# A change to a kernel

A Trainium2 kernel in Tile. Each change is traced through the code before it is run; then its result is given, and at the end why.

## The inputs

From the reference program:

~~~python
D_MODEL = 1024
BATCH = 1
SEQ = 256
DEPTH = 2
GRID_W = 64
CTX_LEN = 256
EPS = 1e-6
N_Q_HEADS = 8
N_KV_HEADS = 2
HEAD_DIM = 64
Q_PER_KV = N_Q_HEADS // N_KV_HEADS
ATTN_WIDTH = N_Q_HEADS * HEAD_DIM
KV_WIDTH = N_KV_HEADS * HEAD_DIM
Q_BLOCK = 128
ROPE_THETA = 10000.0
POOL_WINDOWS = (2, 4, 8, 16)
POOL_GROUP = 128
POOL_WIDTH = POOL_GROUP * len(POOL_WINDOWS)
SG_GROUPS = 4
SG_GROUP_WIDTH = 128
SG_CHUNK = 128
SG_WIDTH = SG_GROUPS * SG_GROUP_WIDTH
CONV_WIDTH = 512
CONV_K = 3
EVEN_IN = ATTN_WIDTH + 2 * KV_WIDTH + POOL_WIDTH
ODD_IN = 2 * SG_WIDTH + 3 * CONV_WIDTH
MIX_WIDTH = ATTN_WIDTH + POOL_WIDTH
N_GROUPS = 4
EXPERTS_PER_GROUP = 4
N_EXPERTS = N_GROUPS * EXPERTS_PER_GROUP
TOP_K = 2
D_EXPERT = 256
ROPE_THETA_2 = 500000.0
NEG_INF = -1e30
NORM_EPS = 1e-6
POS_OFFSET_MAX = 512
PARTIAL_ROT = HEAD_DIM // 4
N_BRANCH = 4
BRANCH_W = 4 * HEAD_DIM
D_FF = 4 * D_MODEL
MLA_HEADS = 4
MLA_NOPE = 64
MLA_ROPE = 32
MLA_V = 64
MLA_Q_LORA = 256
MLA_KV_LORA = 128
def setup_inputs(seed=0):
    out = dict(first_inputs(seed))
    for name, value in second_inputs(seed + 1).items():
        if name != "x":
            out[name + "_2"] = value
    return out
def setup_inputs(seed=0):
    import zlib
    import numpy as np
    out = dict(_drawn_inputs(seed))
    spreads = {}
    factors = {'q_gain': 6.211,
     'k_gain': 5.76,
     'sg_gain': 2.795,
     'router_g_b': 8.0,
     'router_e_b': 8.0,
     'norm1_g_2': 2.725,
     'mla_q_norm_g_2': 8.0,
     'mla_kv_norm_g_2': 8.0,
     'fox_f_bias_2': 3.177,
     'final_g_2': 2.725}
    for name, (base, spread) in spreads.items():
        noise = np.random.default_rng([zlib.crc32(name.encode()), seed]).standard_normal(out[name].shape)
        drawn = base * np.exp(spread * noise) if base else spread * noise
        out[name] = __import__('jax').numpy.asarray(drawn.astype(out[name].dtype))
    for name, factor in factors.items():
        out[name] = (out[name] * factor).astype(out[name].dtype)
    return out
~~~

## The kernel

This version passes the check below. Parts that the changes do not touch are left out, as marked.

~~~python
from contextlib import ExitStack
import numpy as np
import concourse.bass as bass
import concourse.tile as tile
from concourse import mybir
from concourse.bass import ds
from concourse._compat import with_exitstack
F32 = mybir.dt.float32
F32R = mybir.dt.float32r
BF16 = mybir.dt.bfloat16
I32 = mybir.dt.int32
AF = mybir.ActivationFunctionType
# ... lines 13 to 15 left out
D = 1024
S = 256
NK = 8
EPS = 1e-6
NEG = -1.0e30
CAP = 64
# ... lines 22 to 25 left out
CT = {}
def _lay(table, sizes):
    at = 0
    for name, n in sizes:
        table[name] = (at, n)
        at += n
    return at
NPF = _lay(PF, [("c", 8), ("cc", 8), ("mod_b0", 48), ("mod_b1", 48), ("n1g", 16), ("n2g", 16),
                ("pool_scale", 4), ("sg_gain", 4), ("conv", 12), ("n1g2", 16), ("n2g2", 16),
                ("fing", 8), ("qng", 4), ("kvng", 2)])
NPB = _lay(PB, [("qg", 64), ("kg", 64), ("sg_b", 512), ("rb0", 20), ("rb1", 20),
                ])
NCT = _lay(CT, [("ident", 128), ("ones", 128), ("tri", 512), ("inv", 56), ("cmask", 32),
                ("fb", 8)])
C1T = {}
NC1 = _lay(C1T, [("stri", 128), ("sel", 2), ("cos2d", 128), ("sin2d", 128), ("slot", 64), ("first", 4)])
NCB = 128 + 128 + 30 + 512
def build(tc, I, O, stop=None, probe=None):
    nc = tc.nc
    V, A, G, T = nc.vector, nc.scalar, nc.gpsimd, nc.tensor
    es = ExitStack()
    with es:
        const = es.enter_context(tc.tile_pool(name="const", bufs=1))
        ring = es.enter_context(tc.tile_pool(name="ring", bufs=4))
        stage = es.enter_context(tc.tile_pool(name="stage", bufs=1))
        psum = es.enter_context(tc.tile_pool(name="psum", bufs=1, space=PSUM))
        def acc(name="acc"):
            return psum.tile([128, 512], F32, name=name, tag="acc", bufs=2)
        def ops(name="ops"):
            return psum.tile([128, 512], F32, name=name, tag="O", bufs=1)
        def sps(name="sps"):
            return psum.tile([128, 512], F32, name=name, tag="S", bufs=3)
        def tps(name="tps"):
            return psum.tile([128, 512], F32, name=name, tag="T", bufs=2)
        def P(name, ap):
            if probe:
                probe(name, ap)
        cst = const.tile([128, NCT], F32, name="cst")
        pf = const.tile([128, NPF], F32, name="pf")
        cb = const.tile([128, NCB], BF16, name="cb")
# ... lines 66 to 72 stand in the diff
                return cst1[:, a:a + n]
            a, n = CT[name]
            return cst[:, a:a + n]
        def F(name):
            a, n = PF[name]
# ... lines 78 to 100 stand in the diff
        def chunk(name, j, n=2048):
            t = slot_tile()
            nc.sync.dma_start(t[:, :n], I[name][j])
            return t
        def split(src, hi, lo):
            A.copy(hi, src)
            V.tensor_sub(lo, src, hi.bitcast(F32))
        stages = [stage]
        sturn = [0]
        def chunk2(name, j, n=1024):
            t = chunk(name, j, 2 * n)
            out = []
            for i in range(2):
# ... lines 114 to 119 left out
                out.append((hi, lo))
# ... lines 121 to 125 left out
        def mm3(out, ws, xs, first, last, skip=False):
# ... lines 127 to 129 left out
        def pair(shape, name, pool, bufs=1):
            return (pool.tile(shape, F32R, name=name + "h", tag=name + "h", bufs=bufs),
                    pool.tile(shape, F32R, name=name + "l", tag=name + "l", bufs=bufs))
        def token_linear(name, j0, a, done, ncol=512, alloc=acc):
            blocks = (0, 1)
            pss = {b: alloc("tm") for b in blocks}
            nh = 2048 // ncol
            for k in range(NK):
                if k % nh == 0:
                    w = chunk2(name, j0 + k // nh)
                kk = k % nh
                ww = pick(w[kk // (nh // 2)], lambda z: z[:, ncol * (kk % (nh // 2)):ncol * (kk % (nh // 2)) + ncol])
                for b in blocks:
                    for n, aa in enumerate(a):
                        at = pick(aa, lambda z: z[:, k, 128 * b:128 * b + 128])
                        ps = pss[b][:, n * ncol:n * ncol + ncol]
                        first = k == 0 and n == 0
                        T.matmul(ps, at[0], ww[0], start=first, stop=False, skip_group_check=True)
                        T.matmul(ps, at[1], ww[0], start=False, stop=False, skip_group_check=True)
                        T.matmul(ps, at[0], ww[1], start=False, stop=k == NK - 1, skip_group_check=True)
            for b in blocks:
                done(b, pss[b])
        def feature_linear(name, j, a):
            w = chunk2(name, j)
            ps = acc("fm")
            for mm in range(2):
                for k in range(NK):
# ... lines 157 to 180 stand in the diff
                A.activation(out[0][:, k], f, AF.Identity, bias=shift[:, k:k + 1])
                V.scalar_tensor_tensor(out[1][:, k], f, shift[:, k:k + 1], out[0][:, k].bitcast(F32),
                                       op0=ALU.add, op1=ALU.subtract)
        cpad = c1.tile([128, NK, 32], F32, name="cpad")
        V.memset(cpad, 0.0)
        A.activation(cpad[:, :, 0], F("c"), AF.Silu)
        A.activation(cpad[:, :, 1], F("cc"), AF.Silu)
        mods = [c1.tile([128, 48, 2], F32, name=f"mod{i}") for i in range(2)]
        selm = C("sel")
        def mod_block(layer, j, small):
            ps = acc("mps")
            for h in range(2):
                w = chunk(f"mod{layer}", 2 * j + h).rearrange("p (k n) -> p k n", k=4)
                for k in range(4):
                    T.matmul(ps[32 * k:32 * k + 32, :], cpad[:, 4 * h + k, :], w[:, k, :],
                             start=(h == 0), stop=(h == 1), tile_position=(0, 32 * k))
            ms = small.tile([128, 512], F32, name="ms", tag="ms", bufs=2)
            A.copy(ms, ps)
            p2 = acc("m2")
            for q in range(4):
                T.matmul(p2[:, 2 * q:2 * q + 2], ms[:, 128 * q:128 * q + 128], selm,
                         start=True, stop=True)
            b = F(f"mod_b{layer}")[:, 4 * j:4 * j + 4]
            V.tensor_tensor(mods[layer][:, 4 * j:4 * j + 4, :],
                            p2[:, 0:8].rearrange("p (a b) -> p a b", b=2),
                            b.unsqueeze(2).to_broadcast([128, 4, 2]), op=ALU.add)
# ... lines 207 to 213 left out
        def moe(layer, a, work, between):
            small = work
# ... lines 216 to 227 left out
            for b in range(2):
                for q in range(2):
                    tp = tps("atp")
# ... lines 231 to 236 left out
            def t(n, name):
                return small.tile([128, 2, n], F32, name=name, tag=name)
# ... lines 239 to 242 left out
            first = C("first").unsqueeze(1).to_broadcast([128, 2, 4])
# ... lines 244 to 285 left out
            sel, cw = t(16, "sel"), t(16, "cw")
            og4 = og.unsqueeze(3).to_broadcast([128, 2, 4, 4])
            V.tensor_tensor(sel.rearrange("p b (g j) -> p b g j", g=4), og4,
                            sel4.unsqueeze(2).to_broadcast([128, 2, 4, 4]), op=ALU.mult)
            V.tensor_tensor(cw.rearrange("p b (g j) -> p b g j", g=4), og4,
                            w4.unsqueeze(2).to_broadcast([128, 2, 4, 4]), op=ALU.mult)
            rp = tps("rank")
            stri = C("stri")
            T.matmul(rp[:, 0:16], stri, sel[:, 0], start=True, stop=True)
            T.matmul(rp[:, 16:32], stri, sel[:, 1], start=True, stop=False)
            T.matmul(rp[:, 16:32], ones, sel[:, 0], start=False, stop=True)
            T.matmul(rp[:, 32:48], ones, sel[:, 0], start=True, stop=False)
            T.matmul(rp[:, 32:48], ones, sel[:, 1], start=False, stop=True)
            rk = t(16, "rk")
            cn = small.tile([128, 16], F32, name="cn", tag="cn")
            V.scalar_tensor_tensor(rk, sel, 1024.0, rp[:, 0:32].rearrange("p (b n) -> p b n", b=2),
                                   op0=ALU.mult, op1=ALU.add)
            V.tensor_scalar(rk, rk, -1024.0, None, op0=ALU.add)
            V.tensor_copy(cn, rp[:, 32:48])
            P(f"cw{layer}", cw)
# ... lines 306 to 322 stand in the diff
                    for i in range(per):
                        k = per * q + i
                        m = 0
                        for b in range(2):
                            for part in (ah, al):
                                T.matmul(gp_[:, w * i:w * i + w], part[:, b, 128 * k:128 * k + 128],
                                         oh[:, b].rearrange("p e s -> p (e s)"),
                                         start=(m == 0), stop=(m == 3))
                                m += 1
                    (A.copy if q % 2 else V.tensor_copy)(
                        xg[:, per * q:per * q + per].rearrange("p k s -> p (k s)"), gp_)
                return xg
            ys = [sps("y0"), sps("y1"), sps("y2"), tps("y3")]
            def experts(x_, s0, gus, dns, spread, first, last):
                gu = acc("gu")
# ... lines 338 to 346 left out
                sg = small.tile([128, 256], F32, name="sg", tag="sg", bufs=2)
# ... lines 348 to 350 left out
                tp = tps("htp")
# ... lines 352 to 374 left out
                for m in range(NK):
                    for n in range(2):
                        T.matmul(ys[m // 2][:, S * (m % 2):S * (m % 2) + S],
                                 yg[n][:, 128 * m:128 * m + 128], back,
                                 start=(first and m % 2 == 0 and n == 0), stop=last and n == 1,
                                 skip_group_check=True)
# ... lines 381 to 385 left out
            def prepare(q):
                oh, ow = slots(4, rk[:, :, 4 * q:4 * q + 4], cw[:, :, 4 * q:4 * q + 4])
                quarter[q] = gather(oh, 4), ow
            prepare(0)
            for pair_ in range(8):
# ... lines 391 to 393 left out
                xg, ow = quarter[q]
# ... lines 395 to 408 left out
            src, dst = cnt, ov2
            for sh in (1, 2, 4, 8):
                V.tensor_copy(dst[:, 0:sh], src[:, 0:sh])
                V.tensor_tensor(dst[:, sh:], src[:, sh:], src[:, 0:16 - sh], op=ALU.add)
                src, dst = dst, src
# ... lines 414 to 439 left out
            for b in range(2):
                V.tensor_tensor(rks[:, b], picked("pk", rk[:, b].unsqueeze(1).to_broadcast(blk3)), off,
                                op=ALU.add)
                V.tensor_copy(cws_[:, b], picked("pk", cw[:, b].unsqueeze(1).to_broadcast(blk3)))
            ints = small.tile([128, 9], I32, name="ints", tag="ints")
            V.tensor_copy(ints[:, 0:1], cum[:, 15:16])
            V.tensor_copy(ints[:, 1:9], eid)
            def overflow(i, first, last):
# ... lines 448 to 450 left out
                oh, ow = slots(2, rks[:, :, 2 * i:2 * i + 2], cws_[:, :, 2 * i:2 * i + 2])
                xo = gather(oh, 2)
                def dyn(name, idx):
                    t = slot_tile()
                    nc.sync.dma_start(t, I[name][idx].rearrange("o p n -> (o p) n"))
                    return t
                experts(xo, 0, lambda h, e: dyn(f"gu{layer}", ds(eids[e] * 2 + h, 1)),
                        lambda e: dyn(f"dn{layer}", ds(eids[e], 1)),
                        lambda b: ow[:, b].rearrange("p e s -> p (e s)"), first, last)
            over = nc.values_load_multi_w_load_instructions(ints[0:1, 0:1], min_val=0, max_val=8)[1][0]
            with tc.If(over > 0):
                ys = [sps("y0"), sps("y1"), sps("y2"), tps("y3")]
                overflow(0, True, True)
                collect()
                with tc.If(over > 2):
                    ys = [sps("y0"), sps("y1"), sps("y2"), tps("y3")]
                    for i in range(1, 4):
# ... lines 468 to 497 stand in the diff
                V.tensor_reduce(ss, sq, axis=AX.X, op=ALU.add)
# ... lines 499 to 529 stand in the diff
                tp = tps("qtp")
                for j in range(4):
                    T.transpose(tp[:, 128 * j:128 * j + 128],
                                qr[:, b, 2 * j:2 * j + 2].rearrange("p h d -> p (h d)"), ident)
                (A.copy if b else V.tensor_copy)(qT[:, :, 128 * b:128 * b + 128],
# ... lines 535 to 544 stand in the diff
                        T.matmul(sp, qT[64 * g:64 * g + 64, j, 128 * b:128 * b + 128],
                                 kT[64 * g:64 * g + 64, :], start=True, stop=True)
                        mx = wk.tile([128, 3], F32, name="mx", tag="mx", bufs=4)
                        V.tensor_reduce(mx[:, 0:1], sp, axis=AX.X, op=ALU.max)
                        V.tensor_scalar(mx[:, 0:1], mx[:, 0:1], -0.125, None, op0=ALU.mult)
                        pr = wk.tile([128, 512], F32, name="p0", tag="p0", bufs=3)
                        A.activation(pr, sp, AF.Exp, bias=mx[:, 0:1], scale=0.125,
                                     accum_out=mx[:, 1:2])
                        V.reciprocal(mx[:, 2:3], mx[:, 1:2])
                        V.tensor_scalar(pr, pr, mx[:, 2:3], None, op0=ALU.mult)
# ... lines 555 to 588 stand in the diff
                    m = 2 * cj + mm
                    residual(m, ps[:, S * mm:S * mm + S], mods[0][:, 16 + m:17 + m, 0])
        P("h1", xT)
# ... lines 592 to 598 stand in the diff
        if stop == "m0":
            b1.close()
            return
# ... lines 602 to 608 stand in the diff
            sq = wk.tile([128, 8, 128], F32, name="vsq")
            A.activation(sq, vf, AF.Square)
            ss = wk.tile([128, 8], F32, name="vss")
            V.tensor_reduce(ss, sq, axis=AX.X, op=ALU.add)
            A.activation(ss, ss, AF.Sqrt, bias=epst, scale=1.0 / 128)
            V.reciprocal(ss, ss)
            V.tensor_tensor(vf, vf, ss.unsqueeze(2).to_broadcast([128, 8, 128]), op=ALU.mult)
            sgw = wk.tile([128, 4, 128], F32, name="sgw")
            nc.scalar.dma_start(sgw, I["sg_w"])
            sT = wk.tile([128, 4, S], F32, name="sT")
            for g in range(4):
                ps = tps("sgp")
                for b in range(2):
                    T.matmul(ps[:, 128 * b:128 * b + 128], vt[:, b, g], sgw[:, g], start=True, stop=True)
                V.scalar_tensor_tensor(
                    sT[:, g].rearrange("p (b t) -> p b t", b=2),
                    ps[:, :S].rearrange("p (b t) -> p b t", b=2), F("sg_gain")[:, g:g + 1],
                    B("sg_b")[:, 128 * g:128 * g + 128].unsqueeze(1).to_broadcast([128, 2, 128]),
                    op0=ALU.mult, op1=ALU.add)
            mix = pair([128, NK, S], "mix", wk)
# ... lines 629 to 631 left out
            cv = F("conv")
            for part in range(4):
                for cj in range(2):
# ... lines 635 to 637 left out
                    if part in (0, 3):
# ... lines 639 to 641 left out
                        split(f, mix[0][:, o:o + 2], mix[1][:, o:o + 2])
                    elif part == 1:
                        A.copy(hx[:, two], pv)
                    else:
                        V.tensor_tensor(z[:, two], pv, hx[:, two], op=ALU.mult)
                        for m in (2 * cj, 2 * cj + 1):
                            A.activation(zc[:, m], z[:, m], AF.Copy, scale=cv[:, 4 + m:5 + m])
                            V.scalar_tensor_tensor(zc[:, m, 1:S], z[:, m, 0:S - 1], cv[:, m:m + 1],
# ... lines 650 to 656 stand in the diff
                for mm in range(2):
                    m = 2 * cj + mm
                    residual(m, ps[:, S * mm:S * mm + S], mods[1][:, 16 + m:17 + m, 0])
# ... lines 660 to 674 stand in the diff
    V, A, G, T = nc.vector, nc.scalar, nc.gpsimd, nc.tensor
    const, ring, xT = E["const"], E["ring"], E["xT"]
    acc, sps, tps, ops, P, C, F = (E[n] for n in ("acc", "sps", "tps", "ops", "P", "C", "F"))
    ident, identb, causal, cmpm, hsel = (E[n] for n in ("ident", "identb", "causal", "cmpm", "hsel"))
    rms, split, pick, tile_of, mm3, pair = (E[n] for n in ("rms", "split", "pick", "tile_of", "mm3", "pair"))
    chunk2, token_linear, feature_linear = E["chunk2"], E["token_linear"], E["feature_linear"]
    with ExitStack() as es:
        wk = es.enter_context(tc.tile_pool(name="b2", bufs=1))
# ... lines 683 to 685 left out
        nc.scalar.dma_start(posi, I["pos"])
        V.tensor_copy(posf, posi)
        V.tensor_tensor(ang, C("inv").rearrange("p (b n) -> p b n", b=2),
                        posf.unsqueeze(2).to_broadcast([128, 2, 28]), op=ALU.mult)
# ... lines 690 to 711 left out
        def gained(gain):
            hi, lo = pair([128, NK, S], "act", wk)
            for k in range(NK):
                g = gain[:, k:k + 1]
                A.activation(hi[:, k], xT[:, k], AF.Copy, scale=g)
                V.scalar_tensor_tensor(lo[:, k], xT[:, k], g, hi[:, k].bitcast(F32), op0=ALU.mult,
# ... lines 718 to 726 stand in the diff
        stage_b = es.enter_context(tc.tile_pool(name="stage_b", bufs=1))
        E["stages"].append(stage_b)
        fxp = wk.tile([128, 2, 96], F32, name="fxp")
        G.memset(fxp, 0.0)
# ... lines 731 to 746 stand in the diff
                else:
                    V.tensor_scalar(out, ps, rt[:, b:b + 1], None, op0=ALU.mult)
            zr = at.tile([128, 2, 1088], F32, name="zr", tag="zr")
            zv = at.tile([128, 2, 536], F32, name="zv", tag="zv")
# ... lines 751 to 758 left out
            for j in range(3):
                token_linear(f"tm{l}", 2 * j, (a,), tm_done(j), alloc=sps if j == 1 else acc)
            w = chunk2(f"tr{l}", 0, 352)
            for b in range(2):
                ps = sps("tm")
# ... lines 764 to 770 left out
            def rope(x, nh, a0, half):
# ... lines 772 to 774 left out
                s_ = sinT[:, :, a0:a0 + half].unsqueeze(2).to_broadcast(shape)
# ... lines 776 to 784 left out
            kr = at.tile([128, 2, 32], F32, name="kr", tag="kr")
# ... lines 786 to 802 left out
            for b in range(2):
# ... lines 804 to 808 left out
                tp = tps("qit")
                for i in range(3):
                    src = z[:, 768 + 128 * i:896 + 128 * i] if i < 2 else dup4.rearrange("p a d -> p (a d)")
                    T.transpose(tp[:, 128 * i:128 * i + 128], src, ident)
                A.copy(qiT[:, :, 128 * b:128 * b + 128], tp[:, 0:384].rearrange("p (i t) -> p i t", i=3))
                for q in range(2):
                    tp = tps("qkt")
                    for i in range(4):
                        src = dup[:, i].rearrange("p a d -> p (a d)") if q else z[:, 128 * i:128 * i + 128]
# ... lines 818 to 823 left out
            A.activation(gate, zv[:, :, 512:524], AF.Tanh, scale=0.5)
# ... lines 825 to 827 left out
            V.tensor_tensor(fx, zv[:, :, 524:528],
                            C("fb")[:, 4 * l:4 * l + 4].unsqueeze(1).to_broadcast([128, 2, 4]), op=ALU.add)
            V.scalar_tensor_tensor(fy, fx, -1.0, fx, op0=ALU.mult, op1=ALU.min)
            A.activation(fy, fy, AF.Exp)
            A.activation(fy, fy, AF.Ln, bias=1.0)
            V.tensor_scalar(fx, fx, 0.0, None, op0=ALU.min)
            V.tensor_tensor(fxp.rearrange("p b (c h) -> p b c h", c=3)[:, :, :, 0:4],
                            fx.unsqueeze(2).to_broadcast([128, 2, 3, 4]),
                            fy.unsqueeze(2).to_broadcast([128, 2, 3, 4]), op=ALU.subtract)
            cps = tps("cum")
# ... lines 838 to 841 left out
            A.copy(c3, cps[0:96, :S])
            V.tensor_tensor(cr, cps[0:96, :S], c3, op=ALU.subtract)
            A.copy(c3[32:64], cr[32:64])
            A.copy(c3[64:96], cr[64:96])
            V.tensor_tensor(cr[64:96], cr[64:96], c3[64:96], op=ALU.subtract)
# ... lines 847 to 854 stand in the diff
            small_norm(ckv, 1, F("kvng")[:, l:l + 1])
            wu = ring.tile([128, 2048], F32, name="w", tag="w")
            nc.sync.dma_start(wu[:, :1280], I[f"mla{l}"])
# ... lines 858 to 860 left out
            for b in range(2):
                ps = acc("uq")
# ... lines 863 to 865 left out
                A.activation(mq[:, b].rearrange("p h d -> p (h d)"), ps[:, :384], AF.Copy, scale=96.0 ** -0.5)
                ps = sps("ukv")
# ... lines 868 to 870 left out
                A.copy(mv[:, b].rearrange(HD, d=64), pv[:, :, 64:128])
                G.tensor_copy(mk[:, b, :, 64:96], kr[:, b].unsqueeze(1).to_broadcast([128, 4, 32]))
# ... lines 873 to 875 left out
            for b in range(2):
                for src, dst, eng in ((mq[:, b], mqT, V.tensor_copy), (mk[:, b], mkT, A.copy)):
                    tp = tps("mqt")
# ... lines 879 to 882 left out
            for b in range(2):
                nk = 128 * (b + 1)
                dst = sc[:, 0:128] if b == 0 else sc[:, 128:384]
# ... lines 886 to 905 left out
            def best(b):
                s0, s1 = (0, 128) if b == 0 else (128, 384)
                src = sc[:, s0:s1]
                for r in range(8):
# ... lines 910 to 912 left out
                    src = scw[:, s0:s1]
# ... lines 914 to 959 left out
            flip = [0]
            def attend(score, vals, po, mask=None, gates=None, guard=False, first=True, last=True):
# ... lines 962 to 965 left out
                for g in range(2):
                    if mask is None:
                        for c0 in (0, 256):
                            T.matmul(sp[g][:, c0:c0 + 128], identb, causal, start=False, stop=c0 > 0,
                                     skip_group_check=True)
# ... lines 971 to 987 left out
                for g in range(2):
# ... lines 989 to 995 left out
                    tp = tps("ptp")
# ... lines 997 to 1061 left out
            tp = tps("cpt")
# ... lines 1063 to 1094 left out
            for n in (2, 1, 0, 3):
                gts = []
                for q in range(4):
# ... lines 1098 to 1100 left out
                    gts.append(gt)
                w = chunk2(f"wb{l}", n)
                for q in range(4):
                    ps = acc("lf")
# ... lines 1105 to 1113 left out
            mx2 = pair([128, NK, S], "act", wk)
            for q in range(4):
                z = mixs[q].rearrange("p (m t) -> p m t", m=2)
                hi, lo = pick(mx2, lambda z: z[:, 2 * q:2 * q + 2])
                A.activation(hi, z, AF.Copy, scale=0.5)
                V.scalar_tensor_tensor(lo, z, 0.5, hi.bitcast(F32), op0=ALU.mult, op1=ALU.subtract)
            for cj in range(4):
                ps = feature_linear(f"wo{l}", cj, mx2)
                V.tensor_tensor(xT[:, 2 * cj:2 * cj + 2].rearrange("p m t -> p (m t)"), ps,
                                xT[:, 2 * cj:2 * cj + 2].rearrange("p m t -> p (m t)"), op=ALU.add)
            P(f"xa{l}", xT)
            ph.close()
# ... lines 1126 to 1132 stand in the diff
            def up(cj):
                ps = feature_linear(f"up{l}", cj, a)
                hr = ml.tile([128, 2, S], F32, name="hr", tag="hr", bufs=2)
                hf = hr.rearrange("p m t -> p (m t)")
                A.activation(hf, ps, AF.Relu)
                V.tensor_tensor(hf, hf, hf, op=ALU.mult)
                hid[cj] = pair([128, 2, S], "hid", ml, bufs=2)
                split(hr, hid[cj][0], hid[cj][1])
            def down(cj):
                w = chunk2(f"dw{l}", cj)
                hp = hid.pop(cj)
# ... lines 1144 to 1155 left out
            for q in range(4):
                xs = xT[:, 2 * q:2 * q + 2].rearrange("p m t -> p (m t)")
                dr = ml.tile([128, 2, S], F32, name="dr", tag="dr", bufs=2)
                V.tensor_tensor(dr, dn[q].rearrange("p (m t) -> p m t", m=2),
                                r2.unsqueeze(1).to_broadcast([128, 2, S]), op=ALU.mult)
# ... lines 1161 to 1167 stand in the diff
def host_layout(inp):
    f = lambda n: np.ascontiguousarray(np.asarray(inp[n]))
    W = {}
    def stat(w):
# ... lines 1172 to 1184 left out
    pb = np.zeros((128, NPB), np.float32)
    def put(t, table, name, v):
        at, n = table[name]
        t[:, at:at + n] = v
    mod_b = f("mod_b")
    conv = f("conv_w")[0][:, 0]
    for name, v in (("c", fm(f("c"))), ("cc", fm(f("c_ctx"))), ("mod_b0", fm(mod_b[0])),
                    ("mod_b1", fm(mod_b[1])), ("n1g", fm(f("norm1_g"))), ("n2g", fm(f("norm2_g"))),
# ... lines 1193 to 1197 left out
    qg, kg = f("q_gain")[0], f("k_gain")[0]
# ... lines 1199 to 1203 left out
    xT = lambda x: x[0].T.reshape(NK, 128, S).transpose(1, 0, 2)
# ... lines 1205 to 1222 left out
    ow = f("odd_w_in")[0]
# ... lines 1224 to 1236 left out
    fmc = np.concatenate([FOX + r(0, 256), FOX + r(256, 512), MLA + r(0, 256)])
    uq, ukv = f("mla_w_uq_2"), f("mla_w_ukv_2")
    for l in range(2):
# ... lines 1240 to 1245 left out
        W[f"mla{l}"] = np.concatenate([kcols(uq[l]), ukv[l]], 1)
        cw = f("nsa_cmp_w_2")[l].reshape(2, 16, 128, 64)
        ck = cw[0].transpose(1, 0, 2)
        W[f"cmpk{l}"] = np.concatenate([ck, ck], 2).reshape(128, 2048)
# ... lines 1250 to 1256 left out
    c1 = np.zeros((128, NC1), np.float32)
    p, q = r(128)[:, None], r(128)[None, :]
    put(c, CT, "ident", p == q)
    put(c, CT, "ones", 1.0)
    t = r(S)[None, :]
    put(c, CT, "tri", np.concatenate([(p <= t), (p + 128 <= t)], 1))
    put(c1, C1T, "stri", p < q)
    put(c1, C1T, "sel", np.concatenate([p % 32 == 0, p % 32 == 1], 1))
    inv = (10000.0 ** (-np.arange(0, 32, 2, dtype=np.float32) / np.float32(32))).astype(np.float32)
    cs, sn = [], []
    for b in range(2):
        tok = b * 128 + r(128)
        row = (tok // 64).astype(np.float32)[:, None] * inv
        col = (tok % 64).astype(np.float32)[:, None] * inv
        row, col = row.astype(np.float64), col.astype(np.float64)
        cs.append(np.concatenate([np.cos(row), np.cos(row), np.cos(col), np.cos(col)], 1))
        sn.append(np.concatenate([-np.sin(row), np.sin(row), -np.sin(col), np.sin(col)], 1))
    put(c1, C1T, "cos2d", np.concatenate(cs, 1))
    put(c1, C1T, "sin2d", np.concatenate(sn, 1))
    band = np.zeros((S, 4, S), np.float32)
    for g, wd in enumerate((2, 4, 8, 16)):
        for tt in range(S):
            lo, hi = max(tt - wd // 2, 0), min(tt + wd - wd // 2, S)
            band[lo:hi, g, tt] = 1.0 / (hi - lo)
            band[tt, g, tt] -= 1.0
    W["band"] = band.reshape(2, 128, 4, S).transpose(1, 2, 0, 3)
    put(c1, C1T, "slot", np.broadcast_to(r(CAP)[None], (128, CAP)))
    th = np.float32(500000.0)
    fr = lambda n: (th ** (-np.arange(0, n, 2, dtype=np.float32) / np.float32(n))).astype(np.float32)
    put(c, CT, "inv", np.tile(np.concatenate([fr(16), fr(32), fr(8)]), 2)[None])
    put(c1, C1T, "first", np.array([4.0, 3.0, 2.0, 1.0])[None])
    cm = np.concatenate([(16 * r(15)[None] + 31 <= p + 128 * b) for b in range(2)], 1)
    cmask = np.zeros((128, 32), np.float32)
    cmask[:, :30] = cm
    put(c, CT, "cmask", cmask)
# ... lines 1292 to 1298 left out
def kernel(**inputs):
# ... lines 1300 to 1303 left out
    I = {n: nc.dram_tensor(n, a.shape, mybir.dt.from_np(a.dtype), kind="ExternalInput").ap()
# ... lines 1305 to 1310 left out
~~~

## The check

Each version is built for the chip and then run in the instruction-level simulator with its race detector on. The run must end, and the outputs must be finite and agree with the reference within bounds. A version can fail by a data race, a semaphore race, a deadlock, NaN or inf, wrong values, a read of memory that it has not written, or a refusal by the build. The simulator fills memory that was never written with NaN and refuses most reads of bytes that still belong to an earlier tile. Tile gives a tile its slot at its first write; tiles of one tag take their slots in the order in which the code first writes them, while other ready work may be reordered; a deadlock over slots is found when the kernel is built. The race detector takes semaphore waits and drains, with what follows from them, as order. Queue order serves between TensorE's matmuls and transposes, except in the row-tile case below; on another engine it does not order a compute instruction's write after an earlier compute instruction's read, whatever the distance. It also counts as data races, when nothing orders them, two engines on one PSUM bank and 32-partition quadrant, reads included; two matmuls from different row tiles of one tiling mode into one bank and quadrant; and two Pool instructions in which different Q7 cores both read or both write the same 16 partitions, the cores being counted from each operand's start partition. A wait on an engine's compute instruction covers its earlier compute instructions. Most reads of SBUF or PSUM bytes last written under another tensor's name are refused, padding included.

## Change 1, to the kernel above

~~~diff
--- before.py
+++ after.py
@@ -66,7 +66,6 @@
         xT = const.tile([128, NK, S], F32, name="xT")
         nc.scalar.dma_start(pf, I["pf"])
         nc.scalar.dma_start(cst, I["cst"])
-        nc.scalar.dma_start(xT, I["xT"])
         def C(name):
             if name in C1T:
                 a, n = C1T[name]
@@ -78,23 +77,18 @@
             return pf[:, a:a + n]
         b1 = ExitStack()
         c1 = b1.enter_context(tc.tile_pool(name="c1", bufs=1))
-        ring_b = b1.enter_context(tc.tile_pool(name="ring_b", bufs=4))
+        ring_b = b1.enter_context(tc.tile_pool(name="ring_b", bufs=6))
         pb = c1.tile([128, NPB], F32, name="pb")
         cst1 = c1.tile([128, NC1], F32, name="cst1")
-        nc.scalar.dma_start(pb, I["pb"])
-        nc.scalar.dma_start(cst1, I["cst1"])
         def B(name):
             a, n = PB[name]
             return pb[:, a:a + n]
         ident, ones = C("ident"), C("ones")
         epst = const.tile([128, 1], F32, name="epst")
         V.memset(epst, EPS)
-        cbf = c1.tile([128, NCB], F32, name="cbf")
-        nc.scalar.dma_start(cbf, I["cbf"])
-        G.tensor_copy(cb, cbf)
         identb, causal, cmpm, hsel = cb[:, 0:128], cb[:, 128:256], cb[:, 256:286], cb[:, 286:798]
         turn = [0]
-        rings = [ring, ring_b]
+        rings = [ring, ring_b, ring, ring_b, ring_b]
         def slot_tile():
             turn[0] = (turn[0] + 1) % len(rings)
             return rings[turn[0]].tile([128, 2048], F32, name="w", tag="w")
@@ -157,24 +151,34 @@
                     mm3(ps[:, S * mm:S * mm + S], tile_of(w[mm], k), pick(a, lambda z: z[:, k]),
                         k == 0, k == NK - 1)
             return ps
-        def rms(x, nk, out, small, dim):
+        def rms(x, nk, small, dim, after=None):
             ps = tps("nps")
+            tb = small.tile([128, 1], F32, name="tb", tag="tb", bufs=2)
+            A.activation(tb, x[:, 0, 0:1], AF.Sqrt, bias=epst, scale=0.0)
             for k in range(nk):
                 sq = small.tile([128, S], F32, name="sq", tag="sq", bufs=3)
                 A.activation(sq, x[:, k], AF.Square)
-                T.matmul(ps[:, :S], ones, sq, start=(k == 0), stop=(k == nk - 1))
-            A.activation(out, ps[:, :S], AF.Sqrt, bias=epst, scale=1.0 / dim)
-            V.reciprocal(out, out)
+                for b in range(2):
+                    T.matmul(ps[:, b:b + 1], sq[:, 128 * b:128 * b + 128], ones[:, 0:1],
+                             start=(k == 0 and b == 0), stop=(k == nk - 1), skip_group_check=True)
+            rc = small.tile([128, 2], F32, name="rc", tag="rc", bufs=2)
+            A.activation(rc, ps[:, 0:2], AF.Sqrt, bias=epst, scale=1.0 / dim)
+            if after:
+                A.activation(tb, rc[:, 0:1], after, scale=0.0)
+            V.reciprocal(rc, rc)
+            dg = small.tile([128, S], F32, name="dg", tag="dg")
+            for b in range(2):
+                V.tensor_scalar(dg[:, 128 * b:128 * b + 128], ident, rc[:, b:b + 1], None, op0=ALU.mult)
+            rb = tps("rb")
+            T.matmul(rb[:, :S], ones, dg, start=True, stop=True)
+            return rc, rb[:, :S]
         def modulate(x, gain, shift, out, small):
-            r = small.tile([128, S], F32, name="rstd", tag="rstd", bufs=2)
-            rms(x, NK, r, small, D)
+            _, r = rms(x, NK, small, D, after=AF.Exp)
             for k in range(NK):
                 V.scalar_tensor_tensor(out[:, k], x[:, k], gain[:, k:k + 1], r,
                                        op0=ALU.mult, op1=ALU.mult)
                 A.activation(out[:, k], out[:, k], AF.Identity, bias=shift[:, k:k + 1])
-        def modulate2(x, gain, shift, out, small):
-            r = small.tile([128, S], F32, name="rstd", tag="rstd", bufs=2)
-            rms(x, NK, r, small, D)
+        def modulate2(x, r, gain, shift, out, small):
             for k in range(NK):
                 f = small.tile([128, S], F32, name="nf", tag="nf", bufs=2)
                 V.scalar_tensor_tensor(f, x[:, k], gain[:, k:k + 1], r, op0=ALU.mult, op1=ALU.mult)
@@ -306,17 +310,19 @@
             between()
             def slots(n, ranks, weights):
                 shape = [128, n, CAP]
-                oh = small.tile([128, 2, n, CAP], F32R, name="oh", tag=f"oh{n}", bufs=2)
-                ow = small.tile([128, 2, n, CAP], F32, name="ow", tag=f"ow{n}", bufs=2)
+                oh = small.tile([128, 2, n, CAP], F32R, name="oh", tag="oh", bufs=2)
+                ow = small.tile([128, 2, n, CAP], F32, name="ow", tag="ow", bufs=2)
                 for b in range(2):
                     V.tensor_tensor(oh[:, b], C("slot").unsqueeze(1).to_broadcast(shape),
                                     ranks[:, b].unsqueeze(2).to_broadcast(shape), op=ALU.is_equal)
                     V.tensor_tensor(ow[:, b], oh[:, b].bitcast(F32),
                                     weights[:, b].unsqueeze(2).to_broadcast(shape), op=ALU.mult)
                 return oh, ow
+            flip = [0]
             def gather(oh, n):
                 w = n * CAP
-                xg = small.tile([128, NK, w], F32, name="xg", tag=f"xg{n}", bufs=2 if n == 4 else 1)
+                flip[0] ^= 1
+                xg = small.tile([128, NK, w], F32, name="xg", tag="xg" if flip[0] else "a")
                 per = 512 // w
                 for q in range(NK // per):
                     gp_ = (ops if q % 2 else acc)("gps")
@@ -468,30 +474,20 @@
                         overflow(i, i == 1, i == 3)
                     collect()
         with tc.tile_pool(name="l0", bufs=1) as wk:
-            ctxT = wk.tile([128, NK, S], F32, name="ctxT", tag="band")
-            nc.scalar.dma_start(ctxT, I["ctxT"])
+            n1 = F("n1g")
+            nc.scalar.dma_start(xT, I["xT"])
+            _, rx = rms(xT, NK, wk, D)
             for j in range(4):
                 mod_block(0, j, wk)
-            n1 = F("n1g")
             G0 = mod_gain(0, 1, 0, n1[:, 0:8], "G0")
             G0c = mod_gain(0, 1, 1, n1[:, 0:8], "G0c")
-            ac = pair([128, NK, S], "mix", wk)
-            modulate2(ctxT, G0c, mods[0][:, 0:8, 1], ac, wk)
             a = pair([128, NK, S], "a", wk)
-            modulate2(xT, G0, mods[0][:, 0:8, 0], a, wk)
-            kc = wk.tile([128, 2, 2, 64], F32, name="kc")
-            qk = wk.tile([128, 2, 10, 64], F32, name="qk")
+            modulate2(xT, rx, G0, mods[0][:, 0:8, 0], a, wk)
+            qq = wk.tile([128, 2, 8, 64], F32, name="qq", tag="qq")
+            kk = wk.tile([128, 4, 2, 64], F32, name="kk", tag="kk")
             va = wk.tile([128, 4, 128], F32, name="va")
             pt = wk.tile([128, 2, 512], F32, name="pt")
-            def kv_done(b, ps):
-                for n, dst in ((0, kc[:, b]), (1, qk[:, b, 8:10])):
-                    V.tensor_copy(dst, ps[:, 256 * n:256 * n + 128].rearrange("p (h d) -> p h d", d=64))
-                    A.copy(va[:, 2 * n + b], ps[:, 256 * n + 128:256 * n + 256])
-            token_linear("ein_kv", 0, (ac, a), kv_done, ncol=256)
-            token_linear("ein_q", 0, (a,), lambda b, ps: V.tensor_copy(
-                qk[:, b, 0:8], ps.rearrange("p (h d) -> p h d", d=64)), alloc=sps)
-            token_linear("ein_p", 0, (a,), lambda b, ps: A.copy(pt[:, b], ps))
-            def head_rms(x, n, tag):
+            def head_rms(x, n, gain, tag):
                 sq = wk.tile([128, n, 64], F32, name="hsq" + tag, tag="hsq" + tag)
                 A.activation(sq, x, AF.Square)
                 ss = wk.tile([128, n], F32, name="hss" + tag)
@@ -499,31 +495,47 @@
                 A.activation(ss, ss, AF.Sqrt, bias=epst, scale=1.0 / 64)
                 V.reciprocal(ss, ss)
                 V.tensor_tensor(x, x, ss.unsqueeze(2).to_broadcast([128, n, 64]), op=ALU.mult)
-            kcf = kc.rearrange("p b h d -> p (b h) d")
-            head_rms(kcf, 4, "c")
-            V.tensor_tensor(kcf, kcf, B("kg").unsqueeze(1).to_broadcast([128, 4, 64]), op=ALU.mult)
-            head_rms(qk.rearrange("p b h d -> p (b h) d"), 20, "q")
-            V.tensor_tensor(qk[:, :, 0:8].rearrange("p b h d -> p b h d"), qk[:, :, 0:8],
-                            B("qg").unsqueeze(1).unsqueeze(1).to_broadcast([128, 2, 8, 64]), op=ALU.mult)
-            V.tensor_tensor(qk[:, :, 8:10], qk[:, :, 8:10],
-                            B("kg").unsqueeze(1).unsqueeze(1).to_broadcast([128, 2, 2, 64]), op=ALU.mult)
-            qr = wk.tile([128, 2, 10, 64], F32, name="qr")
-            tmp = wk.tile([128, 2, 10, 64], F32, name="rtmp", tag="hsqq")
-            for b in range(2):
+                V.tensor_tensor(x, x, gain.unsqueeze(1).to_broadcast([128, n, 64]), op=ALU.mult)
+            def rope2d(out, x, n, b, tag):
+                tmp = wk.tile([128, n, 64], F32, name="rtmp" + tag, tag="hsq" + tag)
                 def rs(z):
                     return z.rearrange("p h (r s i) -> p h r s i", r=2, s=2)
                 cs_ = C("cos2d")[:, 64 * b:64 * b + 64].unsqueeze(1)
                 sn_ = rs(C("sin2d")[:, 64 * b:64 * b + 64].unsqueeze(1))
-                V.tensor_tensor(qr[:, b], qk[:, b], cs_.to_broadcast([128, 10, 64]), op=ALU.mult)
+                V.tensor_tensor(out, x, cs_.to_broadcast([128, n, 64]), op=ALU.mult)
                 for s_ in range(2):
-                    V.tensor_tensor(rs(tmp[:, b])[:, :, :, s_], rs(qk[:, b])[:, :, :, 1 - s_],
-                                    sn_[:, :, :, s_].to_broadcast([128, 10, 2, 16]), op=ALU.mult)
-                V.tensor_tensor(qr[:, b], qr[:, b], tmp[:, b], op=ALU.add)
+                    V.tensor_tensor(rs(tmp)[:, :, :, s_], rs(x)[:, :, :, 1 - s_],
+                                    sn_[:, :, :, s_].to_broadcast([128, n, 2, 16]), op=ALU.mult)
+                V.tensor_tensor(out, out, tmp, op=ALU.add)
+            token_linear("ein_q", 0, (a,), lambda b, ps: V.tensor_copy(
+                qq[:, b], ps.rearrange("p (h d) -> p h d", d=64)), alloc=sps)
+            ctxT = wk.tile([128, NK, S], F32, name="ctxT", tag="band")
+            nc.sync.dma_start(ctxT, I["ctxT"])
+            nc.sync.dma_start(pb, I["pb"])
+            nc.sync.dma_start(cst1, I["cst1"])
+            _, rctx = rms(ctxT, NK, wk, D)
+            ac = pair([128, NK, S], "mix", wk)
+            modulate2(ctxT, rctx, G0c, mods[0][:, 0:8, 1], ac, wk)
+            head_rms(qq.rearrange("p b h d -> p (b h) d"), 16, B("qg"), "q")
+            qr = wk.tile([128, 2, 8, 64], F32, name="qr")
+            for b in range(2):
+                rope2d(qr[:, b], qq[:, b], 8, b, "q")
+            def kv_done(b, ps):
+                for n in range(2):
+                    V.tensor_copy(kk[:, 2 * n + b],
+                                  ps[:, 256 * n:256 * n + 128].rearrange("p (h d) -> p h d", d=64))
+                    A.copy(va[:, 2 * n + b], ps[:, 256 * n + 128:256 * n + 256])
+            token_linear("ein_kv", 0, (ac, a), kv_done, ncol=256)
+            head_rms(kk.rearrange("p b h d -> p (b h) d"), 8, B("kg"), "k")
+            kr = wk.tile([128, 2, 2, 64], F32, name="kr")
+            for b in range(2):
+                rope2d(kr[:, b], kk[:, 2 + b], 2, b, "k")
+            token_linear("ein_p", 0, (a,), lambda b, ps: A.copy(pt[:, b], ps))
             qT = wk.tile([128, 4, S], F32, name="qT")
             kT = wk.tile([128, 512], F32, name="kT")
             tp = tps("ktp")
             for b in range(4):
-                src = kc[:, b] if b < 2 else qr[:, b - 2, 8:10]
+                src = kk[:, b] if b < 2 else kr[:, b - 2]
                 T.transpose(tp[:, 128 * b:128 * b + 128], src.rearrange("p h d -> p (h d)"), ident)
             V.tensor_copy(kT, tp)
             for b in range(2):
@@ -535,10 +547,29 @@
                                                  tp.rearrange("p (j t) -> p j t", j=4))
             P("qT", qT)
             P("kT", kT)
-            mix = pair([128, NK, S], "mix", wk)
+            mix = pair([128, NK, S], "a", wk)
+            band = wk.tile([128, 4, 2, S], F32, name="band", tag="band")
+            nc.scalar.dma_start(band, I["band"])
+            pw = wk.tile([128, 4, 128], F32, name="pw")
+            nc.scalar.dma_start(pw, I["pool_w"])
+            pd = wk.tile([128, 4, S], F32, name="pd", tag="qq")
+            for g in range(4):
+                ps = acc("pdp")
+                for b in range(2):
+                    T.matmul(ps[:, :S], pt[:, b, 128 * g:128 * g + 128], band[:, g, b], start=(b == 0),
+                             stop=(b == 1))
+                V.tensor_copy(pd[:, g], ps[:, :S])
+                ps = acc("pwp")
+                T.matmul(ps[:, :S], pw[:, g], pd[:, g], start=True, stop=True)
+                psc = F("pool_scale")[:, g:g + 1]
+                A.activation(mix[0][:, 4 + g], ps[:, :S], AF.Copy, scale=psc)
+                V.scalar_tensor_tensor(mix[1][:, 4 + g], ps[:, :S], psc, mix[0][:, 4 + g].bitcast(F32),
+                                       op0=ALU.mult, op1=ALU.subtract)
             for j in range(4):
+                for i in range(2):
+                    mod_block(0, 4 + 2 * j + i, wk)
                 op_ = ops("o0")
-                pts = []
+                ptj = wk.tile([128, 2, 4, S], F32, name="p0T", tag="mixh" if j % 2 else "mixl")
                 for b in range(2):
                     for g in range(2):
                         sp = sps("s0")
@@ -555,34 +586,16 @@
                         tp = tps("p0t")
                         for q in range(4):
                             T.transpose(tp[:, 128 * q:128 * q + 128], pr[:, 128 * q:128 * q + 128], ident)
-                        if b == 0:
-                            pts.append(wk.tile([128, 4, S], F32, name="p0T", tag="p0T", bufs=2))
-                        (A.copy if g else V.tensor_copy)(pts[g][:, :, 128 * b:128 * b + 128],
+                        (A.copy if g else V.tensor_copy)(ptj[:, g, :, 128 * b:128 * b + 128],
                                                          tp.rearrange("p (q t) -> p q t", q=4))
                 for q in range(4):
                     for g in range(2):
-                        T.matmul(op_[64 * g:64 * g + 64, :S], va[:, q, 64 * g:64 * g + 64], pts[g][:, q],
+                        T.matmul(op_[64 * g:64 * g + 64, :S], va[:, q, 64 * g:64 * g + 64], ptj[:, g, q],
                                  start=(q == 0), stop=(q == 3), tile_position=(0, 64 * g))
                 split(op_[:, :S], mix[0][:, j], mix[1][:, j])
-            band = wk.tile([128, 4, 2, S], F32, name="band", tag="band")
-            nc.scalar.dma_start(band, I["band"])
-            pw = wk.tile([128, 4, 128], F32, name="pw")
-            nc.scalar.dma_start(pw, I["pool_w"])
-            pd = wk.tile([128, 4, S], F32, name="pd")
-            for g in range(4):
-                ps = acc("pdp")
-                for b in range(2):
-                    T.matmul(ps[:, :S], pt[:, b, 128 * g:128 * g + 128], band[:, g, b], start=(b == 0),
-                             stop=(b == 1))
-                V.tensor_copy(pd[:, g], ps[:, :S])
-                ps = acc("pwp")
-                T.matmul(ps[:, :S], pw[:, g], pd[:, g], start=True, stop=True)
-                psc = F("pool_scale")[:, g:g + 1]
-                A.activation(mix[0][:, 4 + g], ps[:, :S], AF.Copy, scale=psc)
-                V.scalar_tensor_tensor(mix[1][:, 4 + g], ps[:, :S], psc, mix[0][:, 4 + g].bitcast(F32),
-                                       op0=ALU.mult, op1=ALU.subtract)
-            for j in range(4, 12):
-                mod_block(0, j, wk)
+            cbf = wk.tile([128, NCB], F32, name="cbf", tag="qT")
+            nc.sync.dma_start(cbf, I["cbf"])
+            G.tensor_copy(cb, cbf)
             for cj in range(4):
                 ps = feature_linear("eout", cj, mix)
                 for mm in range(2):
@@ -592,7 +605,7 @@
         n2 = F("n2g")
         with tc.tile_pool(name="m0", bufs=1) as wk:
             G20 = mod_gain(0, 4, 0, n2[:, 0:8], "G20")
-            a = wk.tile([128, NK, S], F32, name="a")
+            a = wk.tile([128, NK, S], F32, name="a", tag="a")
             modulate(xT, G20, mods[0][:, 24:32, 0], a, wk)
             moe(0, a, wk, lambda: [mod_block(1, j, wk) for j in range(4)])
         P("h2", xT)
@@ -602,7 +615,8 @@
         with tc.tile_pool(name="l1", bufs=1) as wk:
             G1 = mod_gain(1, 1, 0, n1[:, 8:16], "G1")
             a = pair([128, NK, S], "a", wk)
-            modulate2(xT, G1, mods[1][:, 0:8, 0], a, wk)
+            _, rx = rms(xT, NK, wk, D)
+            modulate2(xT, rx, G1, mods[1][:, 0:8, 0], a, wk)
             vt = wk.tile([128, 2, 4, 128], F32, name="vt")
             token_linear("oin_v", 0, (a,), lambda b, ps: A.copy(vt[:, b], ps.rearrange("p (g c) -> p g c", g=4)))
             vf = vt.rearrange("p b g c -> p (b g) c")
@@ -650,7 +664,7 @@
                                                    zc[:, m, 1:S], op0=ALU.mult, op1=ALU.add)
                             V.scalar_tensor_tensor(zc[:, m, 0:S - 1], z[:, m, 1:S], cv[:, 8 + m:9 + m],
                                                    zc[:, m, 0:S - 1], op0=ALU.mult, op1=ALU.add)
-            for j in range(4, 12):
+            for j in range(4, 10):
                 mod_block(1, j, wk)
             for cj in range(4):
                 ps = feature_linear("oout", cj, mix)
@@ -660,15 +674,15 @@
         P("h3", xT)
         with tc.tile_pool(name="m1", bufs=1) as wk:
             G21 = mod_gain(1, 4, 0, n2[:, 8:16], "G21")
-            a = wk.tile([128, NK, S], F32, name="a")
+            a = wk.tile([128, NK, S], F32, name="a", tag="a")
             modulate(xT, G21, mods[1][:, 24:32, 0], a, wk)
-            moe(1, a, wk, lambda: None)
+            moe(1, a, wk, lambda: [mod_block(1, j, wk) for j in (10, 11)])
         P("h4", xT)
         if stop == "m1":
             b1.close()
             return
         b1.close()
-        rings.pop()
+        rings[:] = [ring]
         block2(tc, I, O, locals())
 def block2(tc, I, O, E):
     nc = tc.nc
@@ -718,9 +732,10 @@
                                        op1=ALU.subtract)
             return hi, lo
         def row_scale():
+            rc, rb = rms(xT, NK, wk, D)
             r = wk.tile([128, S], F32, name="rstd", tag="rstd", bufs=2)
-            rms(xT, NK, r, wk, D)
-            return r
+            A.copy(r, rb)
+            return rc, r
         tri = C("tri").rearrange("p (b t) -> p b t", b=2)
         HD = "p (h d) -> p h d"
         HB = "p b (h d) -> p b h d"
@@ -731,16 +746,10 @@
         for l in range(2):
             g1_ = F("n1g2")[:, 8 * l:8 * l + 8]
             a = gained(g1_)
-            r1 = row_scale()
+            rt, r1 = row_scale()
             oT = pair([128, 8, S], "oT", wk)
             ph = ExitStack()
             at = ph.enter_context(tc.tile_pool(name=f"at{l}", bufs=1))
-            tp = tps("rtp")
-            rt = at.tile([128, 2], F32, name="rt", tag="rt")
-            for b in range(2):
-                T.transpose(tp[:, 128 * b:128 * b + 128], r1[:, 128 * b:128 * b + 128], ident)
-            for b in range(2):
-                V.tensor_copy(rt[:, b:b + 1], tp[:, 128 * b:128 * b + 1])
             def scaled(out, ps, b, eng):
                 if eng is A:
                     A.activation(out, ps, AF.Copy, scale=rt[:, b:b + 1])
@@ -847,8 +856,7 @@
             A.copy(c3[64:96], cr[64:96])
             iw = zv[:, :, 528:536]
             def small_norm(x, nk, gain):
-                r = at.tile([128, S], F32, name="rsm", tag="rsm")
-                rms(x, nk, r, at, 128 * nk)
+                _, r = rms(x, nk, wk, 128 * nk)
                 for k in range(nk):
                     V.scalar_tensor_tensor(x[:, k], x[:, k], gain[:, k:k + 1], r, op0=ALU.mult, op1=ALU.mult)
             small_norm(cq, 2, F("qng")[:, 2 * l:2 * l + 2])
@@ -1126,7 +1134,7 @@
             ph = ExitStack()
             ml = ph.enter_context(tc.tile_pool(name=f"ml{l}", bufs=1))
             a = gained(F("n2g2")[:, 8 * l:8 * l + 8])
-            r2 = row_scale()
+            _, r2 = row_scale()
             V.tensor_tensor(r2, r2, r2, op=ALU.mult)
             dn = [sps("d0"), sps("d1"), sps("d2"), tps("d3")]
             hid = {}
@@ -1161,7 +1169,7 @@
                 V.tensor_tensor(xs, xs, dr.rearrange("p m t -> p (m t)"), op=ALU.add)
             ph.close()
             P(f"xb{l}", xT)
-        r = row_scale()
+        _, r = rms(xT, NK, wk, D)
         for k in range(NK):
             V.scalar_tensor_tensor(xT[:, k], xT[:, k], F("fing")[:, k:k + 1], r, op0=ALU.mult, op1=ALU.mult)
             nc.sync.dma_start(O["out"][k], xT[:, k])
~~~

### Trace

1. Hunks in order.
- Head: drops the early loads of `xT`, `pb`, `cst1` and `cbf`, and the copy into `cb`; `ring_b` goes from 4 to 6 buffers; `rings` becomes a five-entry rota.
- `rms`: sums in `ps[:, b:b+1]`, new tiles `tb`, `rc`, `dg`, result `rb` in PSUM tag T. `modulate` and `modulate2` take it.
- moe: tags `oh`, `ow` merged over n; `xg` alternates between tags `xg` and `a`.
- l0: `xT` loaded there; `mod_block(0, 0..3)`; q, context and kv reordered; `ctxT`, `pb`, `cst1` loaded on sync after `ein_q`; tags `band`, `mixh/mixl`, `qq`, `qT`, `a` reused; pooling and mod blocks moved; `cbf` loaded late.
- m0, l1, m1: tag `a`, separate `rms`, mod blocks 10 and 11 moved into moe.
- block2: `rings[:] = [ring]`; `row_scale` returns `rc` as `rt`; `small_norm` and the final norm use the new `rms`.

2. The `rms` accumulation. At k=0, b=0 `start` is true; at k=0, b=1 it is false, on another column of the same bank. The Trainium skill's page on PSUM says `first_mm` clears the bits of the whole 2 KiB bank over the quadrants written, and that a later matmul without it overwrites where the bit is clear. Output is [128,1] on all four quadrants, so column 1 at k=0 overwrites and k=1..7 adds. Both columns come from row tile 0 with K=128. This closes.

3. Does `rb` hold the same values as the old row? `dg[q, 128b+t] = ident[q,t]*rc[q,b]`; `ones` transposed times `dg` gives `rc[t,b]` on every partition. `rc` is sqrt(sum/dim + eps), then its reciprocal. `after` reads `rc[:, 0:1]` with scale 0.0 before `V.reciprocal`, and writes only `tb`. In `scalar_tensor_tensor` the one PSUM tensor is `r`; the other input is in SBUF. The values agree.

4. Tag T holds 2 tiles. In l0 `nps` takes one and `rb` the other; `rx` is read last in `modulate2(xT, rx, ...)`, ahead of `rms(ctxT, ...)`, which asks for two more. `mod_block` between them takes only `acc`. No cycle appears in those lines.

5. Moved loads: who writes each constant before its first read?
- `xT`: `nc.scalar.dma_start(xT, I["xT"])` precedes `rms(xT, NK, wk, D)`. Closed.
- `cst` and `pf` still load at the head, so `ident`, `ones` and `F("n1g")` are written. Closed.
- `pb`: first printed read is `B("qg")` in `head_rms(qq...)`, after `nc.sync.dma_start(pb, I["pb"])`. `mod_block` takes its bias from `F(f"mod_b{layer}")`, thus from `pf`. Closed.
- `cb`: the slices at the head are views only; block2 reads them after `G.tensor_copy(cb, cbf)`. Closed on printed lines.
- `cst1`: followed in the next step.

6. `C1T` is `("stri",128), ("sel",2), ("cos2d",128), ...`, so `sel` is columns 128 to 129 of `cst1`. `C` returns `cst1[:, a:a + n]` for a name in `C1T`, and `selm = C("sel")` is such a view. Who reads it? `mod_block`: `T.matmul(p2[:, 2 * q:2 * q + 2], ms[:, 128 * q:128 * q + 128], selm, start=True, stop=True)`.
First trip in l0: `for j in range(4): mod_block(0, j, wk)`, j=0, h=0 and 1, then `ms`, then q=0 reads `selm`. The program so far has loaded `pf`, `cst` and `xT`, and weight chunks. The head's `nc.scalar.dma_start(cst1, I["cst1"])` is removed; the only printed load is `nc.sync.dma_start(cst1, I["cst1"])`, after `token_linear("ein_q", ...)`.
j=0..3 with q=0..3 give 16 matmuls reading `cst1` before its first write in program order.

7. Could tracking put the load ahead of those reads? A read that the code writes first, with a write after it, is a write-after-read pair: the DMA would wait for the matmul, not the reverse. Another move is impossible in data terms too: `mods[0][:, 0:8, 0]` feeds `modulate2` and so `a`, and `a` feeds `ein_q`, which stands before the load. Hence the 16 reads find bytes that nothing has written under the name `cst1`. Could a left-out line write `cst1`? The lines between the `cst1` tile and `mod_block` are mostly in the diff; the gaps hold helpers such as the split pairs, and the changed code itself carries the sole load further down. The suspicion stands.

8. moe tags. `gather` flips first to `xg`, then `a`; four quarters give xg, a, xg, a. `a` as [128,8,256] F32 is 8192 bytes, as is `xg` at w=256. The second gather waits for the reads of `a`; the lines that form `ah`, `al` are left out.

9. l0 reuse. `ctxT` and `band` are 8192 bytes each; `ptj` is 2*4*256*4 = 8192, the same as `mixh`; `pd` and `qq` are 4096; `cbf` is 798*4 = 3192 in a 4096-byte `qT` slot, after its last reader in attention. Mod blocks `4 + 2*j + i` run 4..11, all before `residual`, which reads `16+m`. `kk[:, 2n+b]` puts context at 0,1 and own tokens at 2,3, matching `kT`. No fault here.

10. Layer 1: blocks 4..9 cover columns 16..39, G21 and the shift need 24..39; 10 and 11 come from moe's `between()`. In block2 `rc` has 2 buffers: `rt`, then two `small_norm` calls; the third takes the slot of `rt`, whose printed readers are the `scaled` calls before it. Later uses are left out.

11. Ranking: steps 2 to 4, 9 and 10 leave no printed fault. Step 6 holds on every schedule and is met in the first `mod_block`, near the start: `selm` is read from `cst1` before anything has loaded it. Unwritten memory is NaN in the simulator, but the read itself is the earlier event. The forecast is a failure by a read of memory never written.

Verdict before the run: it reads memory that it has not written, or goes out of bounds (chance of passing: 3 in 100).

### Result

The version read memory that it had not written, or went out of bounds.

~~~text
RuntimeError: Attempt to read data for sbuf tensor cst1_80 (id: 11) accessed memory that's uninitialized
~~~

## Trying a fix

Step 6 found this fault: the uninitialized tensor cst1_80 is `cst1`, read through `selm`. A repair can load it before the first `mod_block(0, j, wk)`; placing that one load behind `xT` in l0 keeps the other loads late.

~~~diff
--- before.py
+++ after.py
@@ -477,4 +477,5 @@
             n1 = F("n1g")
             nc.scalar.dma_start(xT, I["xT"])
+            nc.scalar.dma_start(cst1, I["cst1"])
             _, rx = rms(xT, NK, wk, D)
             for j in range(4):
@@ -513,5 +514,4 @@
             nc.sync.dma_start(ctxT, I["ctxT"])
             nc.sync.dma_start(pb, I["pb"])
-            nc.sync.dma_start(cst1, I["cst1"])
             _, rctx = rms(ctxT, NK, wk, D)
             ac = pair([128, NK, S], "mix", wk)
~~~

The load now comes before all 16 reads of `selm` in the first four blocks, and Tile makes each wait for it. `cos2d`, `stri` and `slot` are read later still. `cst1` already has its own slot, so no space is added. What remains is a second fault hidden behind the early stop: the reuse of `rc` in block2, the shared `a` slot in moe, or a left-out reader. Those look sound on printed lines, so a pass is likelier. Chance of passing: 83 in 100.

The patched version passed the check.

The pass confirms that the late load of `cst1` was the fault and that nothing hidden behind it fails the check; the patched version was not run on a chip. The patch cures the fault with no extra order among the compute lines. It gives up the late load of `cst1` and moves it from the sync to the scalar queue, while `ctxT`, `pb` and `cbf` stay late. Moving only the slice `sel` into the table `CT` would be another place to mend. No run tested the other hunks alone.

## Why change 1 failed

Two rules decide the case. The check refuses a matmul's read of memory that was never written. Tile makes a load written after a read of the same bytes of a tile wait for that read, so the load cannot serve it. In the earlier kernel the head's load of `cst1` protected `selm`. On a chip, not run, the matmul would multiply by whatever SBUF held, so by the code the modulation would be wrong.

The trace in hindsight. The forecast before the first run was right, and step 6 decided it. Step 7 ruled out the load moving ahead, rightly on its first ground, the write after a read. One ground in step 7 is false: "Another move is impossible in data terms too". The load of `cst1` takes no data from `mods`, `a` or `ein_q`, so that chain does not hold it back; the conclusion stands on the first ground. Step 7 also says that the lines between the `cst1` tile and `mod_block` are "mostly in the diff"; fewer than half are, and most of the rest are printed in the listing. In step 10 the words "the third takes the slot of `rt`" mean the third `rc`, which the second `small_norm` call takes. Step 8 rests on the left-out lines that form `ah` and `al`, and step 10 on later readers of `rt`; the patched version keeps these arrangements unchanged, so its pass settles both doubts for the check.

To carry over. When a constant table's load is moved later, list every named slice of that table, views bound early such as `selm` included, and check that each slice's first reader comes after the new load.
